# A change to a kernel

A Trainium2 kernel in Tile. Each change is traced through the code before it is run; then its result is given, and at the end why.

## The inputs

From the reference program:

~~~python
D_MODEL = 2048
BATCH = 1
SEQ = 512
DEPTH = 1
HEAD_DIM = 128
A_Q_HEADS = 8
A_KV_HEADS = 2
A_GROUP = A_Q_HEADS // A_KV_HEADS
WINDOW = 128
A_BLOCK = 128
B_HEADS = 8
GRID_W = 64
WIN_H = 8
WIN_W = 16
Q_COL_BLOCK = 16
K_COL_SPAN = Q_COL_BLOCK + WIN_W
D_FF = 5632
CONV_W = 3
ROPE_THETA = 10000.0
EPS = 1e-6
NEG = -1e30
A_Q_DIM = A_Q_HEADS * HEAD_DIM
A_KV_DIM = A_KV_HEADS * HEAD_DIM
B_DIM = B_HEADS * HEAD_DIM
IN_SPLITS = [A_Q_DIM, A_KV_DIM, A_KV_DIM, B_DIM, B_DIM, B_DIM, D_MODEL, D_MODEL]
IN_COLS = sum(IN_SPLITS)
kernel_name = "hybrid_window_gqa_natten_convglu"
_drawn_inputs = setup_inputs
def setup_inputs(seed: int = 0) -> dict:
    key = jax.random.key(seed)
    ks = jax.random.split(key, 20)
    f32 = jnp.float32
    def nrm(k, shape, scale):
        return jax.random.normal(k, shape, f32) * scale
    L = DEPTH
    return {
        "x": jax.random.normal(ks[0], (BATCH, SEQ, D_MODEL), f32),
        "norm_mix": 1.0 + nrm(ks[1], (L, D_MODEL), 0.02),
        "w_in": nrm(ks[2], (L, D_MODEL, IN_COLS), D_MODEL ** -0.5),
        "a_q_norm": 1.0 + nrm(ks[3], (L, HEAD_DIM), 0.02),
        "a_k_norm": 1.0 + nrm(ks[4], (L, HEAD_DIM), 0.02),
        "a_sink": nrm(ks[5], (L, A_Q_HEADS), 0.5),
        "b_q_norm": 1.0 + nrm(ks[6], (L, HEAD_DIM), 0.02),
        "b_k_norm": 1.0 + nrm(ks[7], (L, HEAD_DIM), 0.02),
        "b_rpb": nrm(ks[8], (L, B_HEADS, 2 * WIN_H - 1, 2 * WIN_W - 1), 0.1),
        "w_branch_a": nrm(ks[9], (L, A_Q_DIM, D_MODEL), A_Q_DIM ** -0.5),
        "w_branch_b": nrm(ks[10], (L, B_DIM, D_MODEL), B_DIM ** -0.5),
        "w_out": nrm(ks[11], (L, D_MODEL, D_MODEL), D_MODEL ** -0.5),
        "norm_ffn": 1.0 + nrm(ks[12], (L, D_MODEL), 0.02),
        "w_up": nrm(ks[13], (L, D_MODEL, 2 * D_FF), D_MODEL ** -0.5),
        "conv_w": nrm(ks[14], (L, CONV_W, 2 * D_FF), CONV_W ** -0.5),
        "conv_b": nrm(ks[15], (L, 2 * D_FF), 0.01),
        "w_down": nrm(ks[16], (L, D_FF, D_MODEL), D_FF ** -0.5),
    }
def setup_inputs(seed=0):
    import zlib
    import numpy as np
    out = dict(_drawn_inputs(seed))
    spreads = {}
    factors = {'norm_mix': 8.0,
     'a_q_norm': 8.0,
     'a_k_norm': 8.0,
     'a_sink': 8.0,
     'b_q_norm': 8.0,
     'b_k_norm': 8.0,
     'b_rpb': 6.726,
     'norm_ffn': 3.904,
     'conv_b': 7.769}
    for name, (base, spread) in spreads.items():
        noise = np.random.default_rng([zlib.crc32(name.encode()), seed]).standard_normal(out[name].shape)
        drawn = base * np.exp(spread * noise) if base else spread * noise
        out[name] = __import__('jax').numpy.asarray(drawn.astype(out[name].dtype))
    for name, factor in factors.items():
        out[name] = (out[name] * factor).astype(out[name].dtype)
    return out
~~~

## The kernel

This version passes the check below. Parts that the changes do not touch are left out, as marked.

~~~python
import math
from collections import deque
from contextlib import ExitStack
from functools import partial
import concourse.bass as bass
import concourse.tile as tile
from concourse import mybir
from concourse.masks import make_identity
from concourse._compat import with_exitstack
F32 = mybir.dt.float32
F32R = mybir.dt.float32r
AF = mybir.ActivationFunctionType
ALU = mybir.AluOpType
AX = mybir.AxisListType
PSUM = bass.MemoryType.PSUM
P = 128
D = 2048
S = 512
NT = S // P
KD = D // P
D_FF = 5632
HD = 128
EPS = 1e-6
ISQ = 1.0 / math.sqrt(HD)
KEPT = (("gffn", 16), ("conv_w", 264), ("conv_b", 88))
# ... lines 26 to 31 stand in the diff
@with_exitstack
def trunk_kernel(
    ctx: ExitStack,
    tc: tile.TileContext,
    x_t, w_in, w_branch_a, w_branch_b, w_out, w_up, w_down,
    norm_mix, small_in, bias_b,
    out,
):
# ... lines 40 to 50 stand in the diff
    banks = {
        "mm": attp("pmm", 4, space=PSUM),
        "tr": attp("ptr", N_TR, space=PSUM),
    }
    def slot(dt=F32):
        return big.tile([P, S], dt, tag="s", name="s", bufs=N_SLOTS)
    def scratch():
        return tmp["p"].tile([P, S], F32, tag="t", name="t", bufs=tmp["n"])
    def bank(tag):
        return banks[tag].tile([P, S], F32, tag=tag, name=tag)
    def dma(dst, src):
        tc.keep_in_program_order(nc.sync.dma_start(dst, src))
    def mm(o, l, r, start, stop):
        nc.tensor.matmul(o, l, r, start=start, stop=stop, skip_group_check=True)
    gmix = const.tile([P, KD], F32, tag="gmix", name="gmix")
    dma(gmix, norm_mix)
    warm = const.tile([P, 1], F32, tag="warm", name="warm")
    nc.vector.memset(warm, 0.0)
    nc.scalar.activation(warm, warm, AF.Square)
    ident = const.tile([P, P], F32, tag="ident", name="ident")
    make_identity(nc, ident)
    mhalf = const.tile([P, 16], F32, tag="mhalf", name="mhalf")
    nc.gpsimd.memset(mhalf, -0.5)
    ones = const.tile([P, P], F32, tag="ones", name="ones")
    nc.gpsimd.memset(ones, 1.0)
# ... lines 76 to 82 stand in the diff
        for name, width in names:
            part[name] = held[:, at:at + width]
            at += width
    gffn, gqb, gkb, mb = part["gffn"], part["gqb"], part["gkb"], part["mask_b"]
    gqa, gka, sink_s, ma, cb = part["gqa"], part["gka"], part["sink"], part["mask_a"], part["conv_b"]
    cw = part["conv_w"].rearrange("p (f w) -> p f w", w=3)
    cos_s = part["cos"].rearrange("p (t f) -> p t f", t=NT)
# ... lines 90 to 96 stand in the diff
    def step(layout, w, cols, acts, evac, k0=0, nk=KD, before=None, pre=None, post=None, rate=RATE):
        width = sum(n for _, n in cols)
        kpb = 1024 // width
        steps.append(partial(
            run_step, layout, kpb, width, nk, acts, evac, before, pre, post, rate))
        for k in range(0, nk, kpb):
            units.append(Plain(w, k0 + k, kpb, cols))
    class Plain:
        def __init__(self, w, k, kpb, cols):
# ... lines 106 to 112 stand in the diff
                    b = a + kpb // pieces
                    dma(
                        view[:, a:b, c0:c0 + n],
# ... lines 116 to 125 stand in the diff
                nc.vector.tensor_tensor(
                    lo[:, c:c + n], self.raw[:, c:c + n], hi[:, c:c + n].bitcast(F32),
# ... lines 128 to 144 stand in the diff
        u = units[at["use"]]
        at["use"] += 1
        return u
    def run_queued(n):
        with tc.high_priority(offset=AHEAD):
            for _ in range(min(n, len(queue))):
                queue.popleft()()
    def run_step(layout, kpb, width, nk, acts, evac, before, pre, post, rate):
        if pre:
            pre()
        outs = width // P if layout == "f" else NT
        ps = [bank("mm") for _ in range(outs)]
        for kb in range(nk // kpb):
            if before:
                before(kb)
            u = next_unit()
            hi, lo = u.hi, u.lo
            advance()
            run_queued(int((kb + 1) * rate) - int(kb * rate))
            for o in range(outs):
                for a in range(kpb):
                    k = kb * kpb + a
                    ah, al = acts[k]
                    c = slice(o * P, (o + 1) * P)
                    if layout == "f":
                        lh, ll, rh, rl = hi[:, a, c], lo[:, a, c], ah, al
                    else:
                        lh, ll, rh, rl = ah[:, c], al[:, c], hi[:, a], lo[:, a]
                    dst = ps[o] if layout == "f" else ps[o][:, :width]
                    mm(dst, lh, rh, k == 0, False)
                    mm(dst, lh, rl, False, False)
                    mm(dst, ll, rh, False, k == nk - 1)
        for o in range(outs):
            evac(o, ps[o])
        if post:
            post()
    last = {}
    def split(src, alloc=slot, g=None):
        hi, lo = alloc(F32R), alloc(F32R)
        if g is None:
            nc.scalar.copy(hi, src)
            nc.vector.tensor_tensor(lo, src, hi.bitcast(F32), ALU.subtract)
        else:
            last["act"] = nc.scalar.activation(hi, src, AF.Copy, scale=g).ins
            last["dve"] = nc.vector.scalar_tensor_tensor(
                lo, src, g, hi.bitcast(F32), op0=ALU.mult, op1=ALU.subtract).ins
        return hi, lo
    def rs_from(ss, n, count):
        nc.vector.tensor_scalar(ss, ss, 1.0 / count, EPS, op0=ALU.mult, op1=ALU.add)
        nc.gpsimd.tensor_tensor(ss, ss, mhalf[:, :n], ALU.pow)
    def square_sum(name, k, src):
        if k == 0:
            sq = sums[name] = tmp["p"].tile([P, S], F32, tag="sq", name="sq", bufs=1)
            nc.scalar.activation(sq, src, AF.Square)
        else:
            one = scratch()
            nc.scalar.activation(one, src, AF.Square)
            nc.vector.tensor_tensor(sums[name], sums[name], one, ALU.add)
    def row_factor(name):
        sq, b = sums[name], bank("tr" if "tr" in banks else "mm")
# ... lines 205 to 208 left out
        nc.vector.tensor_scalar(rs, b[:, :NT], 1.0 / D, EPS, op0=ALU.mult, op1=ALU.add)
        nc.gpsimd.tensor_tensor(rs, rs, mhalf[:, :NT], ALU.pow)
        for t in range(NT):
            dg = scratch()[:, :P]
            nc.vector.tensor_scalar(dg, ident, rs[:, t:t + 1], None, op0=ALU.mult)
            nc.tensor.matmul(b[:, t * P:(t + 1) * P], ones, dg, start=True, stop=True)
        row = const.tile([P, S], F32, tag="row", name="row")
        nc.scalar.copy(row, b)
        return rs, row
    hT, h2T, rows, sums = [], [], {}, {}
    xt, squared = [], []
    def load_xT(n):
        for k in range(len(xt), len(xt) + n):
            xt.append(slot())
            dma(xt[k], x_t[k * P:(k + 1) * P])
    def first_loads():
        load_xT(1)
        hT.append(split(xt[0], g=gmix[:, :1]))
        prep_to(0, pieces=2)
        load_xT(1)
        prep_to(1)
        load_xT(4)
    def split_hT(kb):
        done = len(hT)
        for k in range(done, READY[kb]):
            hT.append(split(xt[k], g=gmix[:, k:k + 1]))
        load_xT(min(READY[min(kb + 3, 7)] , KD) - len(xt))
        if kb == 5:
            load_smalls()
        with tc.issue_after(last["act"]), tc.issue_after(last["dve"]):
            for k in range(len(squared), done):
                squared.append(square_sum("m", k, xt[k]))
        if kb == 7:
            rows["rs"], rows["m"] = row_factor("m")
    def head_square(ps, nh, t, sums):
        raw = att.tile([P, 4, HD], F32, tag="qr", name="qr", bufs=5)
        nc.scalar.activation(raw[:, :nh], ps[:, :nh * HD].rearrange("p (h d) -> p h d", d=HD),
                             AF.Copy, scale=rows["rs"][:, t:t + 1])
        sq = scratch().rearrange("p (h d) -> p h d", d=HD)
        nc.scalar.activation(sq[:, :nh], raw[:, :nh], AF.Square)
        rs = sums[:, t, :nh]
        nc.vector.tensor_reduce(rs, sq[:, :nh], AX.X, ALU.add)
        rs_from(rs, nh, HD)
        return raw
    def head_norm(raw, nh, t, sums):
        nc.vector.tensor_tensor(
            raw[:, :nh], raw[:, :nh],
            sums[:, t, :nh].unsqueeze(2).to_broadcast([P, nh, HD]), ALU.mult)
    def rotary(raw, nh, g, t):
        nc.vector.tensor_tensor(
            raw[:, :nh], raw[:, :nh], g.unsqueeze(1).to_broadcast([P, nh, HD]), ALU.mult)
        r4 = raw.rearrange("p h (two f) -> p h two f", two=2)[:, :nh]
        a = scratch().rearrange("p (h two f) -> p h two f", two=2, f=HD // 2)[:, :nh]
        b = scratch().rearrange("p (h two f) -> p h two f", two=2, f=HD // 2)[:, :nh]
        cs = cos_s[:, t].unsqueeze(1).unsqueeze(1).to_broadcast([P, nh, 2, HD // 2])
        sn = sin_s[:, t].unsqueeze(1).unsqueeze(1).to_broadcast([P, nh, 2, HD // 2])
        nc.vector.tensor_tensor(a, r4, cs, ALU.mult)
        nc.vector.tensor_tensor(b, r4, sn, ALU.mult)
        nc.vector.tensor_tensor(r4[:, :, 0], a[:, :, 0], b[:, :, 1], ALU.subtract)
        nc.vector.tensor_tensor(r4[:, :, 1], a[:, :, 1], b[:, :, 0], ALU.add)
    def heads_T(tiles, h, g=None, grid=False):
# ... lines 270 to 274 left out
        return split(b, g=g)
    def row_heads(cols, nh, rotate, finish, on_evac=None, then=(), **kw):
        tiles, sums, res = [None] * NT, small.tile([P, NT, 4], F32, tag="rq", name="rq", bufs=3), [None] * nh
        def evac(t, ps):
            if on_evac:
                on_evac(t, ps)
            tiles[t] = head_square(ps, nh, t, sums)
        def rows_of(t):
            head_norm(tiles[t], nh, t, sums)
            if rotate is not None:
# ... lines 285 to 287 left out
        def post():
            queue.extend(partial(rows_of, t) for t in range(NT))
            queue.extend(partial(head, h) for h in range(nh))
            queue.extend(then)
        step("t", w_in, cols, hT, evac, post=post, rate=ATTENTION_RATE, **kw)
        return res
    def split_rows(vh, vl, ps, rs):
        nc.scalar.activation(vh, ps, AF.Copy, scale=rs)
        nc.vector.scalar_tensor_tensor(
            vl, ps, rs, vh.bitcast(F32), op0=ALU.mult, op1=ALU.subtract)
    def v_b(pair):
        raws, res = [], [None] * 2
        def evac(m, ps):
            v = att.tile([P, S], F32, tag="v", name="v", bufs=4)
            nc.scalar.copy(
                v.rearrange("p (j r c) -> p j r c", j=4, r=8),
                ps.rearrange("p (r j c) -> p j r c", j=4, r=8))
            raws.append(v)
        def head(h):
            v = raws[h].rearrange("p (j r c) -> p j r c", j=4, r=8)
            nc.vector.tensor_tensor(
                v, v, rows["m"].rearrange("p (r j c) -> p j r c", j=4, r=8), ALU.mult)
# ... lines 310 to 313 left out
            res[h] = split(b)
        step("f", w_in, [(C_VB + pair * 256, 256)], hT, evac,
             post=lambda: queue.extend(partial(head, h) for h in range(2)),
             rate=ATTENTION_RATE)
        return res
    def kq_b(pair, v):
# ... lines 320 to 323 left out
        res = row_heads(
            [(C_QB + pair * 256, 256), (C_KB + pair * 256, 256)], 4, None, finish,
            then=[partial(run, 0), partial(run, 1)] + [behind] * (pair == 3))
    def kv_a(**kw):
        vh, vl = [], []
        def evac_v(t, ps):
            if t % 2 == 0:
                vh.append(slot(F32R))
                vl.append(slot(F32R))
            half = slice((t % 2) * 256, (t % 2) * 256 + 256)
            split_rows(vh[-1][:, half], vl[-1][:, half], ps[:, 256:], rows["rs"][:, t:t + 1])
        k = row_heads([(C_KVA, 512)], 2, gka, heads_T, on_evac=evac_v, **kw)
        return k, (vh, vl)
    def q_a(half, k, v):
        def run(i):
            behind(attention_a(half * 4 + i, res[i], k, v))
        res = row_heads([(C_QA + half * 512, 512)], 4, gqa, heads_T,
                        then=[partial(run, i) for i in range(4)])
    pending = []
    def behind(finish=None):
        if pending:
            pending.pop()()
        if finish:
            pending.append(finish)
    def attention(dst, q, k, v_at, add_bias, sink_h=None, grid=False):
        nm = small.tile([P, 4], F32, tag="nm", name="nm")
        sm = small.tile([P, 4], F32, tag="sm", name="sm")
        pr, spans = [], []
        for j in range(4):
            k0, k1 = max(0, j - 1), min(4, j + 2)
            n = (k1 - k0) * P
            b = bank("tr")
            qh, ql = q[0][:, j * P:(j + 1) * P], q[1][:, j * P:(j + 1) * P]
            kh, kl = k[0][:, k0 * P:k1 * P], k[1][:, k0 * P:k1 * P]
            mm(b[:, :n], qh, kh, True, False)
            mm(b[:, :n], qh, kl, False, False)
            mm(b[:, :n], ql, kh, False, True)
            s = att.tile([P, 384], F32, tag="p", name="p", bufs=N_P)
            add_bias(j, k0, n, b[:, :n], s[:, :n])
            nc.vector.tensor_reduce(nm[:, j:j + 1], s[:, :n], AX.X, ALU.max, negate=True)
            pr.append(s)
            spans.append((k0, k1, n))
        if sink_h is not None:
            nc.vector.tensor_scalar(nm, nm, nsink[:, sink_h:sink_h + 1], None, op0=ALU.min)
        for j in range(4):
            n = spans[j][2]
            nc.scalar.activation(
                pr[j][:, :n], pr[j][:, :n], AF.Exp, bias=nm[:, j:j + 1], accum_out=sm[:, j:j + 1])
        if sink_h is not None:
            es = small.tile([P, 4], F32, tag="es", name="es")
            nc.scalar.activation(es, nm, AF.Exp, bias=sink_s[:, sink_h:sink_h + 1])
            nc.vector.tensor_tensor(sm, sm, es, ALU.add)
        rc = small.tile([P, 4], F32, tag="rc", name="rc")
        nc.vector.reciprocal(rc, sm)
        for j in range(4):
            n = spans[j][2]
            nc.scalar.activation(pr[j][:, :n], pr[j][:, :n], AF.Copy, scale=rc[:, j:j + 1])
        return partial(attention_out, dst, pr, spans, v_at, grid)
    def attention_out(dst, pr, spans, v_at, grid):
        acc = bank("tr")
        for kt in range(4):
# ... lines 385 to 391 left out
            ph = att.tile([P, 384], F32R, tag="ph", name="ph", bufs=2)
            pl = att.tile([P, 384], F32R, tag="pl", name="pl", bufs=2)
            nc.scalar.copy(ph[:, :n], b[:, :n])
            nc.vector.tensor_tensor(pl[:, :n], b[:, :n], ph[:, :n].bitcast(F32), ALU.subtract)
            vh, vl = v_at(kt)
            o = acc[:, j0 * P:j1 * P]
            mm(o, vh, ph[:, :n], kt == 0, False)
            mm(o, vh, pl[:, :n], False, False)
            mm(o, vl, ph[:, :n], False, kt == 3)
        res = att.tile([P, S], F32, tag="o", name="o", bufs=2)
        if grid:
            nc.scalar.copy(
                res.rearrange("p (r j c) -> p j r c", j=4, r=8),
                acc.rearrange("p (j r c) -> p j r c", j=4, r=8))
        else:
            nc.scalar.copy(res, acc)
        nc.scalar.dma_start(dst, res)
    def attention_b(h, q, k, v):
        bias = att.tile([P, 384], F32, tag="bias", name="bias", bufs=2)
        dma(bias, bias_b[:, h * 384:(h + 1) * 384])
        def add_bias(j, k0, n, ps, s):
            off = (k0 - j + 1) * P
            m0, nt = ((0, 2), (32, 3), (32, 3), (80, 2))[j]
            nc.vector.scalar_tensor_tensor(
                s, ps, ISQ, bias[:, off:off + n], op0=ALU.mult, op1=ALU.add)
            s4 = s.rearrange("p (i r c) -> p i r c", i=nt, c=16)
            msk = mb[:, m0:m0 + nt * 16].rearrange("p (i c) -> p i c", c=16)
            nc.vector.tensor_tensor(
                s4, s4, msk.unsqueeze(2).to_broadcast([P, nt, 8, 16]), ALU.add)
# ... lines 421 to 423 left out
            add_bias, grid=True)
    def attention_a(h, q, k, v):
        g = h // 4
        def add_bias(j, k0, n, ps, s):
            off = (k0 - j + 1) * P
            nc.vector.scalar_tensor_tensor(
                s, ps, ISQ, ma[:, off:off + n], op0=ALU.mult, op1=ALU.add)
        def v_at(kt):
            c = (kt % 2) * 256 + g * P
            return v[0][kt // 2][:, c:c + P], v[1][kt // 2][:, c:c + P]
        return attention(out_a[h], q, k[g], v_at, add_bias, sink_h=h)
    dram = pool("dram", 1, space=bass.MemoryType.DRAM)
    out_a = [dram.tile([P, S], F32, name=f"out_a{h}") for h in range(8)]
    out_b = [dram.tile([P, S], F32, name=f"out_b{h}") for h in range(8)]
    ka, va = kv_a(before=split_hT, pre=first_loads)
    q_a(0, ka, va)
    v = v_b(0)
    q_a(1, ka, va)
    for pair in range(4):
# ... lines 443 to 516 stand in the diff
        y = src.rearrange("p j (t n) -> p (j t) n", t=2)
        one, two = (scratch().rearrange("p (t n) -> p t n", t=2) for _ in range(2))
        t = one[:, 0], one[:, 1], two[:, 0], two[:, 1]
        nc.vector.tensor_tensor(
            one, y[:, 3::-3], y[:, 1].unsqueeze(1).to_broadcast([P, 2, 256]), ALU.subtract)
# ... lines 522 to 585 stand in the diff
    def gates(c0, base, evac, **kw):
        step("f", w_in, [(c0 + base * P, 512)], hT, lambda m, ps: evac(base + m, ps), **kw)
    def branch(w, m0, acts, evac, **kw):
        step("f", w, [(m0 * P, 512)], acts, lambda m, ps: evac(m0 + m, ps), nk=8, **kw)
    def sigmoid(m, ps, s):
        nc.vector.tensor_tensor(s, ps, rows["m"], ALU.mult)
        nc.scalar.activation(s, s, AF.Sigmoid)
    half = {}
    def slot_of(tag):
        if tag is None:
            return slot()
        if tag not in half:
            half[tag] = quad(tag)
            return half[tag][:, 0]
        return half.pop(tag)[:, 1]
    def gate_first(store):
        def evac(m, ps):
            tag = {2: "u", 3: "o"}.get(m // 4) if store is sg else None
            store[m] = slot_of(tag)
            sigmoid(m, ps, store[m])
        return evac
    def gate_after(m, ps):
        s = scratch()
        sigmoid(m, ps, s)
        nc.vector.tensor_tensor(ra[m], ra[m], s, ALU.mult)
    def evac_a(m, ps):
        if m < 8:
            nc.vector.tensor_tensor(ra[m], ps, ra[m], ALU.mult)
        else:
            ra[m] = slot_of("a" if m < 12 else None)
            nc.scalar.copy(ra[m], ps)
    def evac_b(m, ps):
        s, r = sg[m], ra[m]
        nc.vector.tensor_tensor(s, ps, s, ALU.mult)
        nc.vector.tensor_tensor(r, r, s, ALU.add)
        merged[m] = split(r)
    def split_out(dst, src):
        for o in src:
            t = scratch()
            dma(t, o)
            dst.append(split(t))
    for blk in range(2):
        gates(C_GA, blk * 4, gate_first(ra))
    def before_a():
        end_attention()
        split_out(oa, out_a)
    for blk in range(4):
        branch(w_branch_a, blk * 4, oa, evac_a, pre=before_a if blk == 0 else None)
    for blk in range(2, 4):
        gates(C_GA, blk * 4, gate_after)
    def before_b(kb):
        if kb >= 4:
            split_out(ob, out_b[2 * kb - 8:2 * kb - 6])
    for blk in range(4):
        gates(C_GB, blk * 4, gate_first(sg), before=before_b if blk == 3 else None)
# ... lines 641 to 647 stand in the diff
            m = 2 * j + i
            nc.scalar.activation(scaled[j][:, i], x2[m], AF.Copy, scale=gffn[:, m:m + 1])
    def form_pair(j):
        if j not in scaled:
            scale_pair(j)
        h2[j] = forms(scaled.pop(j))
    def project_out(n):
        def pre():
            for m in range(4 * n, 4 * n + 4):
                x2[m] = slot()
                dma(x2[m], x_t[m * P:(m + 1) * P])
        def before(kb):
            if n == 1 and kb in (2, 5):
                form_pair(0 if kb == 2 else 1)
            if n == 2 and kb == 3:
                scale_pair(2)
                scale_pair(3)
            if n == 3 and kb in (2, 4, 6, 7):
                form_pair({2: 2, 4: 3, 6: 4, 7: 5}[kb])
# ... lines 667 to 673 stand in the diff
                wst_ctx.close()
                ffn["w"] = ctx.enter_context(tc.tile_pool(name="w", bufs=2, reuse_waits="tile"))
                prep_to(at["use"] + 1)
                form_pair(6)
                form_pair(7)
        step("f", w_out, [(n * 512, 512)], merged, evac, pre=pre, before=before, post=post)
    for n in range(4):
        project_out(n)
    pairs_ff = D_FF // 256
    act = [dram.tile([P, 2, S], F32, name=f"act{j}") for j in range(pairs_ff)]
    def scale(u):
        keep(nc.vector.tensor_tensor(
            u, u, rows["f"].unsqueeze(1).to_broadcast([P, 2, S]), ALU.mult))
    def conv(u, idx):
        o, before, after = quad("o"), quad("a"), quad("a")
        for m in range(2):
            i = idx + m
            keep(nc.scalar.activation(
                o[:, m], u[:, m], AF.Identity, bias=cb[:, i:i + 1], scale=cw[:, i, 1:2]))
            keep(nc.scalar.activation(before[:, m], u[:, m], AF.Copy, scale=cw[:, i, 0:1]))
            keep(nc.scalar.activation(after[:, m], u[:, m], AF.Copy, scale=cw[:, i, 2:3]))
# ... lines 695 to 762 stand in the diff
    import numpy as np
    import concourse.bacc as bacc
    from concourse.bass_utils import run_bass_kernel_spmd
    a = {k: np.asarray(v) for k, v in inputs.items()}
    f = np.float32
    cols = lambda v: np.ascontiguousarray(v.reshape(-1, P).T)
    rep = lambda v: np.ascontiguousarray(np.broadcast_to(v.reshape(1, -1), (P, v.size)))
    half = HD // 2
    inv = (10000.0 ** (-np.arange(half) * (2.0 / HD))).astype(f)
    ang = (np.arange(S, dtype=f)[:, None] * inv[None, :]).astype(np.float64)
    tab = lambda v: np.ascontiguousarray(
        v.astype(f).reshape(NT, P, half).transpose(1, 0, 2))
    qi, ki = np.arange(P)[:, None], np.arange(384)[None, :] - P
    mask_a = np.where(np.abs(qi - ki) <= 128, 0.0, -1e30).astype(f)
    def col_mask(j, t0, t1):
        qc = 16 * j + np.arange(P)[:, None] % 16
        kc = 16 * t0 + np.arange(16 * (t1 - t0))[None, :]
        cs = np.clip(qc - 8, 0, 48)
        return np.where((kc >= cs) & (kc < cs + 16), 0.0, -1e30)
# ... lines 782 to 797 left out
    arrays = {
# ... lines 799 to 801 left out
        "w_up": a["w_up"][0], "w_down": a["w_down"][0],
        "norm_mix": cols(a["norm_mix"][0]),
        "small": np.concatenate([
# ... lines 805 to 809 left out
    args = [nc.dram_tensor(n, v.shape, mybir.dt.from_np(v.dtype), kind="ExternalInput").ap()
            for n, v in arrays.items()]
    args.append(nc.dram_tensor("out_x", (D, S), F32, kind="ExternalOutput").ap())
    with tile.TileContext(nc, schedule_with_timeline_sim=True) as tc:
        trunk_kernel(tc, *args)
    r = run_bass_kernel_spmd(nc, [arrays], core_ids=[0])
    return np.ascontiguousarray(r.results[0]["out_x"].T).reshape(1, S, D)
~~~

## The check

Each version is built for the chip and then run in the instruction-level simulator with its race detector on. The run must end, and the outputs must be finite and agree with the reference within bounds. A version can fail by a data race, a semaphore race, a deadlock, NaN or inf, wrong values, a read of memory that it has not written, or a refusal by the build. The simulator fills memory that was never written with NaN and refuses most reads of bytes that still belong to an earlier tile. Tile gives a tile its slot at its first write; tiles of one tag take their slots in the order in which the code first writes them, while other ready work may be reordered; a deadlock over slots is found when the kernel is built.

## Change 1, to the kernel above

~~~diff
--- before.py
+++ after.py
@@ -26,6 +26,7 @@
 SMALLS = (("gqb", 1), ("gkb", 1), ("sink", 8), ("gqa", 128), ("gka", 128),
           ("cos", 256), ("sin", 256), ("mask_a", 384), ("mask_b", 112))
 N_SLOTS, N_P, N_TR, AHEAD = 56, 8, 4, 400
+FILL, EDGE = 100, 24
 ATTENTION_RATE, RATE = 1.25, 3
 READY = (2, 4, 6, 9, 12, 15, 16, 16)
 C_QA, C_KVA, C_QB, C_KB, C_VB, C_GA, C_GB = 0, 1024, 1536, 2560, 3584, 4608, 6656
@@ -40,11 +41,12 @@
     nc = tc.nc
     pool = lambda name, bufs, **kw: ctx.enter_context(tc.tile_pool(name=name, bufs=bufs, **kw))
     const = pool("const", 1)
+    small = pool("small", 4)
+    fill = pool("fill", 1)
     big = pool("big", 1)
-    small = pool("small", 4)
-    pool("edge", 1, side="right").tile([P, 8], F32, tag="edge", name="edge")
+    pool("edge", 1, side="right").tile([P, EDGE], F32, tag="edge", name="edge")
     wst_ctx, att_ctx, f_ctx = ExitStack(), ExitStack(), ExitStack()
-    wst = wst_ctx.enter_context(tc.tile_pool(name="wst", bufs=3, reuse_waits="tile"))
+    wst = {"p": wst_ctx.enter_context(tc.tile_pool(name="wst", bufs=3, reuse_waits="tile"))}
     attp = lambda name, bufs, **kw: att_ctx.enter_context(tc.tile_pool(name=name, bufs=bufs, **kw))
     att = attp("att", 1, side="right")
     tmp = {"p": attp("tmp", 1, side="right"), "n": 4}
@@ -76,7 +78,8 @@
     nsink = const.tile([P, 8], F32, tag="nsink", name="nsink")
     n_kept = sum(width for _, width in KEPT)
     smalls = const.tile([P, n_kept], F32, tag="smalls", name="smalls")
-    masks = att.tile([P, small_in.shape[1] - n_kept], F32, tag="masks", name="masks")
+    fill.tile([P, FILL], F32, tag="fill", name="fill")
+    masks = att.tile([P, 1280], F32, tag="masks", name="masks")
     part = {}
     for held, names in ((smalls, KEPT), (masks, SMALLS)):
         at = 0
@@ -90,7 +93,7 @@
     sin_s = part["sin"].rearrange("p (t f) -> p t f", t=NT)
     def load_smalls():
         dma(smalls, small_in[:, :n_kept])
-        dma(masks, small_in[:, n_kept:])
+        dma(masks[:, :small_in.shape[1] - n_kept], small_in[:, n_kept:])
         nc.vector.tensor_scalar(nsink, sink_s, -1.0, None, op0=ALU.mult)
     steps, units, queue = [], [], deque()
     at = {"load": 0, "sums": 0, "prep": 0, "use": 0}
@@ -106,7 +109,7 @@
             self.w, self.k, self.kpb, self.cols = w, k, kpb, cols
         def load(self, pieces=1):
             kpb = self.kpb
-            self.raw = wst.tile([P, 1024], F32, tag="raw", name="raw", bufs=3)
+            self.raw = wst["p"].tile([P, 1024], F32, tag="raw", name="raw", bufs=3)
             view, c0 = self.raw.rearrange("p (a n) -> p a n", a=kpb), 0
             for c, n in self.cols:
                 for a in range(0, kpb, kpb // pieces):
@@ -116,10 +119,12 @@
                         self.w[(self.k + a) * P:(self.k + b) * P, c:c + n].rearrange(
                             "(a p) n -> p a n", p=P))
                 c0 += n
-        def prep(self, pieces=1):
+        def prep(self, *between, pieces=1):
             self.load(pieces)
-            hi = wst.tile([P, 1024], F32R, tag="hi", name="hi", bufs=2)
-            lo = wst.tile([P, 1024], F32R, tag="lo", name="lo", bufs=2)
+            for work in between:
+                work()
+            hi = wst["p"].tile([P, 1024], F32R, tag="hi", name="hi", bufs=2)
+            lo = wst["p"].tile([P, 1024], F32R, tag="lo", name="lo", bufs=2)
             n = 1024 // pieces
             for c in range(0, 1024, n):
                 nc.scalar.copy(hi[:, c:c + n], self.raw[:, c:c + n])
@@ -128,17 +133,20 @@
                     ALU.subtract)
             self.hi = hi.rearrange("p (a n) -> p a n", a=self.kpb)
             self.lo = lo.rearrange("p (a n) -> p a n", a=self.kpb)
-    def prep_to(n, **kw):
+    def prep_to(n, between=(), **kw):
         for u in units[at["prep"]:n + 1]:
             if isinstance(u, Product) and "w" not in ffn:
-                return
-            u.prep(**kw)
+                break
+            u.prep(*between, **kw)
+            between = ()
             at["prep"] += 1
-    def advance():
-        prep_to(at["use"] + 1)
-        for phase, d in (("sums", 2), ("load", 4 if "single" in ffn else 6)):
-            while at[phase] < len(batches) and batches[at[phase]].ready(phase, at["use"] + d):
-                getattr(batches[at[phase]], phase)()
+        for work in between:
+            work()
+    def advance(*between):
+        prep_to(at["use"] + 1, between)
+        for phase, d in (("sums", 2), ("load", 4)):
+            while at[phase] < len(products_) and products_[at[phase]].ready(phase, at["use"] + d):
+                getattr(products_[at[phase]], phase)()
                 at[phase] += 1
         make_early()
     def next_unit():
@@ -443,74 +451,59 @@
         kq_b(pair, v)
         if pair < 3:
             v = v_b(pair + 1)
-    ffn, batches, early, made = {}, [], [], []
+    ffn, products_, early, made = {}, [], deque(), deque()
     keep = tc.keep_in_program_order
-    class Twin:
-        def __init__(self, w, d, c, first, kept):
-            self.w, self.first = w[d][:, :, :, :, c:c + 256], first
-            self.kept = kept and dram.tile([P, 4, 512], F32, name=f"sums{first}")
+    class Product:
+        def __init__(self, w, first, kept):
+            self.w, self.first = w, first
+            self.kept = dram.tile([P, 4, 256], F32, name=f"sums{first}") if kept else None
+            self.made = False
         def ready(self, phase, n):
             return "f" in ffn and not early and self.first <= n
         def load(self):
-            self.x = ffn["f"].tile([P, 4, 512], F32, tag="x", name="x", bufs=3)
-            for f, (a, h) in enumerate(((0, 0), (1, 0), (1, 1), (0, 1))):
-                dma(self.x[:, f].rearrange("p (b n) -> p b n", b=2), self.w[:, :, a, h])
+            f = self.f = ffn["f"].tile([P, 7, 256], F32, tag="f", name="f", bufs=4)
+            dma(f[:, 0:2], self.w[:, :, 0])
+            dma(f[:, 2], self.w[:, 1, 1])
+            if self.made:
+                dma(f[:, 3:], self.kept)
+            else:
+                dma(f[:, 6], self.w[:, 0, 1])
         def sums(self):
-            self.s = ffn["f"].tile([P, 3, 512], F32, tag="s", name="sm", bufs=1)
-            x, s = self.x, self.s
-            keep(nc.vector.tensor_tensor(s[:, 1], x[:, 0], x[:, 3], ALU.add))
-            keep(nc.vector.tensor_tensor(x[:, 3], x[:, 3], x[:, 2], ALU.add))
-            keep(nc.vector.tensor_tensor(s[:, 0], s[:, 1], x[:, 2], ALU.add))
-            keep(nc.vector.tensor_tensor(s[:, 2], s[:, 0], x[:, 1], ALU.add))
+            if not self.made:
+                f = self.f
+                keep(nc.vector.tensor_tensor(
+                    f[:, 3:5], f[:, 2::-2], f[:, 6].unsqueeze(1).to_broadcast([P, 2, 256]),
+                    ALU.add))
+                keep(nc.vector.tensor_tensor(f[:, 5], f[:, 4], f[:, 2], ALU.add))
+                keep(nc.vector.tensor_tensor(f[:, 6], f[:, 5], f[:, 1], ALU.add))
         def store(self):
-            nc.gpsimd.dma_start(self.kept[:, 0], self.x[:, 3])
-            nc.gpsimd.dma_start(self.kept[:, 1:], self.s)
-        def part(self, b, i):
-            return (self.s if b else self.x)[:, :, i * 256:i * 256 + 256]
-    class Single:
-        def __init__(self, twin, i):
-            self.twin, self.i, self.first = twin, i, twin.first + i
-        def ready(self, phase, n):
-            return "single" in ffn and self.first <= n
-        def load(self):
-            f = self.f = ffn["f"].tile([P, 7, 256], F32, tag="f", name="f", bufs=4)
-            w = self.twin.w[:, self.i]
-            dma(f[:, 0:2], w[:, :, 0])
-            dma(f[:, 2], w[:, 1, 1])
-            if self.twin.kept is False:
-                dma(f[:, 3], w[:, 0, 1])
-            else:
-                dma(f[:, 3:], self.twin.kept[:, :, self.i * 256:self.i * 256 + 256])
-        def sums(self):
-            if self.twin.kept is False:
-                f = self.f
-                keep(nc.vector.tensor_tensor(f[:, 5], f[:, 0], f[:, 3], ALU.add))
-                keep(nc.vector.tensor_tensor(f[:, 3], f[:, 3], f[:, 2], ALU.add))
-                keep(nc.vector.tensor_tensor(f[:, 4], f[:, 5], f[:, 2], ALU.add))
-                keep(nc.vector.tensor_tensor(f[:, 6], f[:, 4], f[:, 1], ALU.add))
-        def part(self, b, i):
-            return self.f[:, 4:] if b else self.f[:, :4]
+            nc.gpsimd.dma_start(self.kept, self.f[:, 3:])
+            self.made = True
+        def prep(self, *between):
+            self.parts = []
+            for b, (tag, n) in enumerate((("a", 4), ("b", 3))):
+                if between:
+                    between[b]()
+                hi = ffn["w"].tile([P, n, 256], F32R, tag="h" + tag, name="wh", bufs=2)
+                lo = ffn["w"].tile([P, n, 256], F32R, tag="l" + tag, name="wl", bufs=2)
+                f = self.f[:, 4 * b:4 * b + n]
+                keep(nc.scalar.copy(hi, f))
+                keep(nc.vector.tensor_tensor(lo, f, hi.bitcast(F32), ALU.subtract))
+                self.parts += [(hi[:, i], lo[:, i]) for i in range(n)]
+            for work in between[2:]:
+                work()
     def make_early():
         if "f" not in ffn or not early:
             return
-        move = ("load", "sums", "store")[len(made)]
-        getattr(early[0], move)()
-        made.append(move)
-        if move == "store":
-            made.clear()
-            early.pop(0)
-    class Product:
-        def __init__(self, batch, i):
-            self.batch, self.i = batch, i
-        def prep(self):
-            self.parts = []
-            for b, (tag, n) in enumerate((("a", 4), ("b", 3))):
-                hi = ffn["w"].tile([P, n, 256], F32R, tag="h" + tag, name="wh", bufs=2)
-                lo = ffn["w"].tile([P, n, 256], F32R, tag="l" + tag, name="wl", bufs=2)
-                f = self.batch.part(b, self.i)
-                keep(nc.scalar.copy(hi, f))
-                keep(nc.vector.tensor_tensor(lo, f, hi.bitcast(F32), ALU.subtract))
-                self.parts += [(hi[:, i], lo[:, i]) for i in range(n)]
+        made.append(0)
+        if len(made) % 5 == 0:
+            return
+        n = len(made) - len(made) // 5 - 1
+        for move, i in (("store", n - 2), ("sums", n - 1), ("load", n)):
+            if 0 <= i < len(early):
+                getattr(early[i], move)()
+        if n - 2 == len(early) - 1:
+            early.clear()
     def quad(tag):
         return ffn["q"].tile([P, 2, S], F32, tag=tag, name=tag, bufs=2)
     def forms(src):
@@ -522,64 +515,67 @@
         nc.vector.tensor_tensor(t[2], t[0], y[:, 0], ALU.add)
         nc.vector.tensor_tensor(t[3], t[2], y[:, 2], ALU.subtract)
         res = []
-        for v in (y[:, 0], y[:, 2], t[3], t[1], t[2], t[0], y[:, 3]):
+        for v in (y[:, 0], y[:, 2], t[3], t[1], t[0], t[2], y[:, 3]):
             o = slot(F32R)
             nc.scalar.copy(o[:, :256], v)
             nc.vector.tensor_tensor(o[:, 256:], v, o[:, :256].bitcast(F32), ALU.subtract)
             res.append(o)
         return res
-    def products(w, c, pairs, acts, evac, before=None, single=False, kept=()):
+    def products(w, c, acts, evac, before=None, kept=()):
         def run():
             ps = []
-            for i, j in enumerate(pairs):
+            for i in range(8):
                 if before:
                     before(i)
                 u = next_unit()
                 for f, (wh, wl) in enumerate(u.parts):
                     if i == 0:
                         ps.append(bank("mm"))
-                    a = acts[j][f]
+                    a = acts[i][f]
                     for m in range(2):
                         o, s = ps[f][:, m * 256:(m + 1) * 256], slice(m * P, (m + 1) * P)
                         mm(o, wh[:, s], a[:, :256], i == m == 0, False)
                         mm(o, wh[:, s], a[:, 256:], False, False)
-                        mm(o, wl[:, s], a[:, :256], False, i == len(pairs) - 1 and m == 1)
-                if i == len(pairs) - 1:
-                    combine(ps, evac)
-                advance()
+                        mm(o, wl[:, s], a[:, :256], False, i == 7 and m == 1)
+                advance(*(combine(ps, evac) if i == 7 else ()))
                 run_queued(1)
-            if before:
-                before(len(pairs))
         steps.append(run)
-        v = w.rearrange("(d b a p) (h n) -> d p b a h n", b=2, a=2, p=P, h=2)
-        for j in pairs[::2]:
-            t = Twin(v, j // 2, c, len(units), j // 2 in kept)
-            held = [Single(t, 0), Single(t, 1)] if single else [t, t]
-            batches.extend(held if single else held[:1])
-            units.extend(Product(b, i) for i, b in enumerate(held))
-            if j // 2 in kept:
-                early.append(t)
+        v = w.rearrange("(d b p) (h n) -> d p b h n", b=2, p=P, h=2)
+        for i in range(8):
+            u = Product(v[i, :, :, :, c:c + 256], len(units), i in kept)
+            units.append(u)
+            products_.append(u)
+            if i in kept:
+                early.append(u)
     def combine(ps, evac):
-        q1, q2, q4, q5, q6, q7, q3 = [p.rearrange("p (m n) -> p m n", m=2) for p in ps]
+        q1, q2, q4, q5, q7, q6, q3 = [p.rearrange("p (m n) -> p m n", m=2) for p in ps]
         v = lambda: scratch().rearrange("p (m n) -> p m n", m=2)
         top, low, p1, v2 = quad("u"), quad("u"), v(), v()
         left, right = slice(0, 256), slice(256, 512)
-        keep(nc.scalar.copy(p1, q1))
-        keep(nc.vector.tensor_tensor(top[:, :, left], q2, p1, ALU.add))
-        keep(nc.vector.tensor_tensor(v2, p1, q6, ALU.subtract))
-        keep(nc.vector.tensor_tensor(p1, v2, q5, ALU.add))
-        keep(nc.vector.scalar_tensor_tensor(v2, q7, -1.0, v2, op0=ALU.mult, op1=ALU.subtract))
-        keep(nc.vector.tensor_tensor(low[:, :, right], v2, q5, ALU.subtract))
-        keep(nc.vector.tensor_tensor(low[:, :, left], v2, q4, ALU.subtract))
-        keep(nc.vector.tensor_tensor(top[:, :, right], q3, p1, ALU.add))
-        evac(top, low)
+        add = lambda *args: keep(nc.vector.tensor_tensor(*args))
+        def one():
+            keep(nc.scalar.copy(p1, q1))
+            add(top[:, :, left], q2, p1, ALU.add)
+            keep(nc.scalar.copy(low[:, :, left], q4))
+            keep(nc.scalar.copy(low[:, :, right], q5))
+        def two():
+            add(v2, p1, q6, ALU.subtract)
+            add(p1, v2, low[:, :, right], ALU.add)
+            keep(nc.vector.scalar_tensor_tensor(
+                v2, q7, -1.0, v2, op0=ALU.mult, op1=ALU.subtract))
+            add(top[:, :, right], q3, p1, ALU.add)
+        def three():
+            both = low.rearrange("p m (t n) -> p m t n", t=2)
+            add(both, v2.unsqueeze(2).to_broadcast([P, 2, 2, 256]), both, ALU.subtract)
+            evac(top, low)
+        return one, two, three
     def end_attention():
         run_queued(len(queue))
         behind()
         att_ctx.close()
         ffn["q"] = pool("q", 2, side="right")
         tmp["p"], tmp["n"] = pool("tmp2", 1, side="right"), 3
-        ffn["f"] = f_ctx.enter_context(tc.tile_pool(name="f", bufs=3, side="right"))
+        ffn["f"] = f_ctx.enter_context(tc.tile_pool(name="f", bufs=4, side="right"))
         banks.clear()
         banks["mm"] = pool("pmm2", 8, space=PSUM)
     ra, sg, merged, oa, ob = {}, {}, [None] * KD, [], []
@@ -641,7 +637,7 @@
     for blk in range(4):
         branch(w_branch_b, blk * 4, ob, evac_b)
     x2, h2, scaled = [None] * KD, {}, {}
-    total = [[dram.tile([P, 2, S], F32, name=f"total{h}{s}") for s in range(4)] for h in range(2)]
+    total = [dram.tile([P, 2, S], F32, name=f"total{j}") for j in range(KD // 2)]
     def scale_pair(j):
         scaled[j] = quad("a")
         for i in range(2):
@@ -667,7 +663,7 @@
         def evac(o, ps):
             m = 4 * n + o
             nc.vector.tensor_tensor(x2[m], ps, x2[m], ALU.add)
-            nc.gpsimd.dma_start(total[m // 8][m % 8 // 2][:, m % 2], x2[m])
+            nc.gpsimd.dma_start(total[m // 2][:, m % 2], x2[m])
             square_sum("f", m, x2[m])
         def post():
             if n == 3:
@@ -695,68 +691,69 @@
         nc.gpsimd.dma_start(o[:, :, 1:], before[:, :, :S - 1], accum_op=ALU.add)
         nc.gpsimd.dma_start(o[:, :, :S - 1], after[:, :, 1:], accum_op=ALU.add)
         return o
+    parts = [range(pairs_ff // 2), range(pairs_ff // 2, pairs_ff)]
+    acts = [[], []]
+    pending_act = [lambda: None]
     def up(s):
         def evac(gate, val):
             held = {}
+            def silu():
+                keep(nc.scalar.activation(held["g"], held["g"], AF.Silu))
             def out_part():
                 g, v = held["g"], held["v"]
-                keep(nc.scalar.activation(g, g, AF.Silu))
                 keep(nc.vector.tensor_tensor(v, g, v, ALU.mult))
                 nc.gpsimd.dma_start(act[s], v)
             wait = lambda: None
             queue.extend((
-                partial(scale, gate), lambda: held.update(g=conv(gate, 2 * s)),
-                wait, partial(scale, val), lambda: held.update(v=conv(val, 44 + 2 * s)),
-                wait, wait, out_part))
+                wait, partial(scale, gate), pending_act.pop(),
+                lambda: held.update(g=conv(gate, 2 * s)), wait, partial(scale, val), silu,
+                lambda: held.update(v=conv(val, 44 + 2 * s))))
+            pending_act.append(out_part)
         def before(i):
             if s == 0 and i == 5:
                 rows["f"] = row_factor("f")[1]
             if s == pairs_ff - 1 and i >= 1:
-                form_down(0, i - 1)
+                split_act(0, i - 1)
             if s == pairs_ff - 1 and i == 6:
                 f_ctx.close()
-                ffn["f"] = ctx.enter_context(
-                    tc.tile_pool(name="f2", bufs=4, side="right", reuse_waits="tile"))
-                ffn["single"] = True
-                advance()
-        products(w_up, s * 256, range(8), h2, evac, before=before)
-    def down(part, pairs, nxt=()):
-        last = not nxt
-        skip = len(pairs) - len(nxt)
-        for s in range(4):
-            old = []
-            def evac(top, low, s=s, old=old):
-                for h, t in enumerate((top, low)):
-                    if not last:
-                        nc.gpsimd.dma_start(total[h][s], t, accum_op=ALU.add)
-                    else:
-                        nc.vector.tensor_tensor(t, t, old[h], ALU.add)
-                        m = 8 * h + 2 * s
-                        nc.scalar.dma_start(
-                            out[m * P:(m + 2) * P].rearrange("(m p) n -> p m n", p=P), t)
-            def before(i, s=s, old=old):
-                if last and i == len(pairs) - 2:
-                    for h in range(2):
-                        old.append(quad("a"))
-                        dma(old[h], total[h][s])
-                if s == 3:
-                    for n in FORM[part][i]:
-                        form_down(part + 1, n)
-            products(w_down, s * 256, pairs, down_forms[part], evac, before=before,
-                     single=True, kept=[d for d in range(11) if d % 3 != 2])
-    down_forms = {0: {}, 1: {}, 2: {}}
-    def form_down(part, j):
-        a = quad("a")
-        dma(a, act[j])
-        down_forms[part][j] = forms(a)
-    FORM = {0: [()] + [(8 + i,) for i in range(8)],
-            1: [()] + [(16 + i,) for i in range(6)] + [(), ()],
-            2: [()] * 9}
+                wst["p"] = ctx.enter_context(
+                    tc.tile_pool(name="wst2", bufs=3, side="right", reuse_waits="tile"))
+        products(w_up, s * 256, h2, evac, before=before,
+                 kept=range(8) if s in (0, pairs_ff - 1) else (2, 3, 7))
+    def split_act(part, n):
+        if n < len(parts[part]):
+            a = quad("a")
+            dma(a, act[parts[part][n]])
+            acts[part] += [split(a[:, i]) for i in range(2)]
+    def down(part, n):
+        held = []
+        def before(kb):
+            if part == n == 0:
+                if kb + 7 < len(parts[0]):
+                    split_act(0, kb + 7)
+                if kb == 9:
+                    queue.append(pending_act.pop())
+            if part == 0 and n == 3:
+                split_act(1, kb)
+            if kb == 6:
+                for j in range(2):
+                    held.append(quad("u"))
+                    dma(held[j], total[2 * n + j])
+        def evac(o, ps):
+            m, x = 4 * n + o, held[o // 2]
+            nc.vector.tensor_tensor(x[:, o % 2], ps, x[:, o % 2], ALU.add)
+            if part == 0:
+                if o % 2:
+                    nc.gpsimd.dma_start(total[m // 2], x)
+            else:
+                nc.scalar.dma_start(out[m * P:(m + 1) * P], x[:, o % 2])
+        step("f", w_down, [(n * 512, 512)], acts[part], evac, k0=2 * parts[part][0],
+             nk=2 * len(parts[part]), before=before, rate=1)
     for s in range(pairs_ff):
         up(s)
-    down(0, range(0, 8), range(8, 16))
-    down(1, range(8, 16), range(16, 22))
-    down(2, range(16, 22))
+    for part in range(2):
+        for n in range(4):
+            down(part, n)
     for st in steps:
         st()
 def kernel(**inputs):
~~~

### Trace

**1. Diff, hunk by hunk.**
- New constants `FILL`, `EDGE`. `small` moves ahead of `big`; a `fill` pool holds one 400-byte tile; `edge` grows by 64 bytes; `wst` becomes a dict.
- `masks` becomes 1280 wide; the DMA fills its first columns.
- `Plain.prep` and `prep_to` take `between` callables; `advance` walks `products_`, sums at +2, loads at +4.
- `Twin`/`Single` become one `Product` with a seven-row tile `f` (bufs 4) and an optional DRAM `kept`; `make_early` becomes a pipeline.
- `forms` swaps entries 4 and 5; `combine` is split in three; `total` is eight DRAM tiles.
- `up` delays `out_part`; `wst2` opens on the right; `down` becomes plain matmul steps.

**2. Do the product terms still match?**
Old parts: W00, W10, W11, W01+W11, W00+W01+W11, W00+W01, all four.
New `load`: f0=W00, f1=W10, f2=W11, f6=W01. `f[:, 2::-2]` is rows 2, 0, so f3=W11+W01 and f4=W00+W01. Then f5=f4+f2 and f6=f5+f1. Entries 4 and 5 are swapped.
`forms` has `t[0], t[2]` where it had `t[2], t[0]`, and `combine` unpacks `q7, q6` where it had `q6, q7`. All three swaps agree.
Rows: old `(d b a p)` gives unit 2d+b rows 256(2d+b)+128a+p; new `v[i]` gives 256i+128b+p. These are the same.

**3. Does `combine` compute the same result?**
Old: v2=q1−q6, p1=v2+q5, v2=−q7−v2, low right=v2−q5, low left=v2−q4, top right=q3+p1.
New: q4 and q5 are copied into `low`; `two` uses the copied q5; `three` does v2−low over both halves, with v2 broadcast [P,2,2,256]. Identical. Its in-place write covers the same elements as its input. Every DVE instruction has at most one PSUM input, as the Trainium skill's PSUM page requires.
Are all three pieces always run? `Product.prep` runs `between[0]`, `between[1]`, then `between[2:]`; `Plain.prep` runs all; `prep_to` runs leftovers. Yes.

**4. Does the early pipeline end before normal loads?**
Kept units: 8 for s=0, 8 for s=21, 3 each for 20 others: 76. Calls: length 1 gives n=0, 4 gives 3, 5 returns, 6 gives 4. Clearing needs n−2=75, n=77, length 97 (97−19−1).
Advances after `end_attention`: branch a 16, gates 16, gates 32, branch b 16, `project_out` 32: 112. The list clears 15 calls before the products. Loads need use ≥ U0−4, so `not early` holds.
Per unit: load, then sums, then store of `f[:, 3:]`, [P,4,256], into a `kept` of that shape. Later `load` sees `made` and fills rows 0-2 and 3-6; an unmade one fills 0-2 and 6, and `sums` writes 3-5 before prep. No row is read unwritten.

**5. Are sums ready before prep, and are there enough `f` slots?**
At the last `project_out` advance, use=U0: sums reach U0+2, loads reach U0+4, five tiles for four slots. The fifth DMA waits for U0's reads, traced later in `post`. Those reads need only earlier SP loads. The old code did likewise: four twins up to U0+6 in three slots, with kept-order DMAs and kept-order copies. That shows the ordering chain does not tie SP to ACT. Later, prep of use+1 precedes the load of use+4, leaving three live. No cycle.

**6. Is the space enough?**
Attention phase: big 114688; wst 3·4096+4·4096=28672; att 5120+10240+8192+12288+6144+4096+3072=49152; tmp 10240. Sum 202752. Const about 4.8 KB, small about 0.7 KB, fill about 416, edge 96: near 208.8 KB against about 212,800 bytes, as far as printed lines show.
FFN phase: 114688+28672+q 24576+tmp2 8192+f 4·7168=28672: 204800, plus about 6 KB, near 210.8 KB. Old `f` took 24576+6144=30720, so this falls by 2048. `w` is 28672, equal to `wst`; `wst2` is 28672, equal to the closed `f`. Fits.

**7. Is `f` closed too early?**
At s=21, i=6, the advance of i=5 had use=21·8+6 and prepped through 21·8+7. All `f` reads are traced. The advance of i=6 preps unit 22·8, a `Plain`, in `wst2`, already open.

**8. Queue and `act` order.**
Eight items per `up`, one run per product: item 1 at i=7, items 2-8 at the next i=0..6. So both `u` tiles are fully used before the next `combine`. `out_part` of s−1 is item 3, before `conv` of the gate takes an `o` slot; two `o` slots suffice.
For s=21, items 2-8 run at kb=0..6 of the first `down`; the last `out_part` is appended at kb=9 and run there. `act[21]` is read at `down(0, 3)`, kb=10. Written first.

**9. A forward wait on `u`?**
In `down(0, 0)` at kb=6, `before` loads `held` into two `u` tiles, but `conv` of `val` is traced afterwards, in that kb's `run_queued`. The second DMA thus waits for later-traced ACT reads. Does that `conv` need SP? Its `o` slot was freed at kb=1; its `a` slots come from the gate's `after` and `split_act(0, 10)`, whose DMA precedes on SP. The raw load behind the DMA feeds a `hi` copy that is not kept in order, so ACT can run `conv` first. By the evidence of step 5 this resolves.

**10. Slots and down indices.**
`h2` fills 56 slots. At s=21, i, `split_act(0, i-1)` takes 4 while product i−1 freed 7. Part 0 ends with 44. In n=3, part 1 takes 4 per kb: 12 are free for kb 0-2, and kb=3 uses pair 0's four.
nk=22, 11 units, k0=0 and 22; `acts[part] +=` mutates the list the step holds. Pair kb exists before kb: 0-6 in `up`, 7-10 at kb 0-3.
`held[o // 2]` is `total[m // 2]`; part 0 stores it after the odd half; part 1 reloads and writes each `out` block. All 16 blocks are covered.

**11. Smaller places.**
SMALLS sums to 1274, inside 1280; the six spare columns are never read. `fill` is never accessed. `for part in range(2)` rebinds the dict `part`, whose views were already taken.

**12. Weighing.**
No fault stands. The riskiest new access is the `held` DMA into `val`'s slot, closed by `lambda: held.update(v=conv(val, 44 + 2 * s))`, which depends on nothing behind that DMA. The residual risk is a slot deadlock there, or space from unseen lines. The forecast is a pass.

Verdict before the run: it passes the check (chance of passing: 86 in 100).

### Result

The version deadlocked.

~~~text
DeadlockException: Deadlock detected!
Tile u_21104 (needed by I-21105, InstDMACopy from kernel.py::64) is waiting for a slot of tag 'u' (without tag= or offset=, a tile's tag is its name) of pool 'q' (bufs=2); all of that tag's slots are held by u_20844, u_21102.
If the tiles on a line above must be live at the same time, raise bufs= for their tag or give some of them another tag.
  line 810, in kernel: with tile.TileContext(nc, schedule_with_timeline_sim=True) as tc:
~~~

## Trying a fix

Step 9 found this wait but cleared it wrongly. In `down(0, 0)` at `kb == 6`, `u_21102` and `u_21104` are the two `held` tiles; `u_20844` is the last `up`'s `low`, queued as `val`. Its readers, in `conv(val, 44 + 2 * s)`, are the eighth queued item. One item runs in the last product and one per `kb`, so that item comes in kb 6's `run_queued`, after `before(6)`. The load `I-21105` thus waits for a release traced later. In between, `advance` traces a raw load behind that DMA and its `hi` copy on the scalar engine; likely the kept `conv` cannot pass that copy, which closes the cycle. The change's `if kb == 6:` set it off. The repair must trace both loads after `conv`, and before `evac`; a third `u` buffer would cost 4096 bytes.

~~~diff
--- before.py
+++ after.py
@@ -736,5 +736,5 @@
             if part == 0 and n == 3:
                 split_act(1, kb)
-            if kb == 6:
+            if kb == 7:
                 for j in range(2):
                     held.append(quad("u"))
~~~

At kb 7 the last `conv` of `val` is already traced, so both `held` loads wait only for earlier readers; later calls wait for the previous `evac` and its stores, also earlier. Each step has 11 blocks, so `held` is filled before `evac`. No tile or byte is added. The remaining risk is a value or race fault that the deadlock hid, since the failing version never reached the simulator. Chance of passing: 85 in 100.

The patched version passed the check.

The run confirms that requesting the `held` tiles at `kb == 7` lets the build finish and the check pass; the version was not run on a chip. It cures the fault, giving up one block of prefetch distance in all eight `down` calls, though only the first needed it. "The repair must trace both loads after `conv`" is too strong: `held[0]` takes the gate's freed slot. The `hi` copy edge stays unproven.

## Why change 1 failed

The deciding rule is in the message: while every slot of a tag is held, the next tile's first write waits for a release. Here the request is traced ahead of the reads that bring the release, because `run_step` calls `before(kb)` ahead of `run_queued`. Such a wait resolves only if those reads can run without anything that stands behind the waiting DMA. The run shows that they could not; it does not name the edge that returns.

Before the change no DMA loaded into tag `u`. The running total came in through `old.append(quad("a"))`, only in the last part, long after the last `up` had drained its queue. At `kb == 7` the wait points backwards again, to reads already traced, so the order itself is mended.

On a chip. The build stops while the instructions are being ordered, so no program exists and nothing reaches a chip.

The trace in hindsight. Step 9 found the place and the forward wait, then dismissed it: "By the evidence of step 5 this resolves." Step 5 inferred from the old code's twins that "the ordering chain does not tie SP to ACT". That was an inference about a helper whose body is not printed, carried to another tag and another point in the schedule; one surviving forward wait does not make the next one safe. The deadlock also refutes step 9's "so ACT can run `conv` first". Why the `f` wait survived stays open.

Step 12 repeated the error as fact: `conv` "depends on nothing behind that DMA". Its "No fault stands" falls with it. Step 8's count of items 2-8 at kb=0 to 6 is right and already gave the collision. With two `u` slots and three tiles, it should have weighed more heavily against a pass. The patched version moves only that request and passes, so no other fault in the change showed in the check.

To carry over. When a change prefetches into a tag whose tiles are still read by queued work, count the slots and the trip on which the last reader is traced. Treat a program-ordered DMA that needs that reader's slot, and is traced before it, as a likely slot deadlock unless the reader is shown to need nothing that stands behind the DMA. Do not close it by analogy with another tag's wait.
